# Stick-breaking attention repacked per head pair into two mixed PSUM banks, with merged split and weight buffers and a single broadcast of the row norms

A Trainium2 kernel in Tile, reviewed for correctness before it was run.

## The reference

~~~python
import math
import jax, jax.numpy as jnp
from jax import lax
import numpy as np
D_MODEL = 1024
BATCH = 1
SEQ = 256
DEPTH = 2
HEAD_DIM = 64
MEM_HEADS = 4
MEM_WIDTH = MEM_HEADS * HEAD_DIM
SB_HEADS = (D_MODEL - MEM_WIDTH) // (2 * HEAD_DIM)
MOBA_HEADS = SB_HEADS
SB_WIDTH = SB_HEADS * HEAD_DIM
MOBA_WIDTH = MOBA_HEADS * HEAD_DIM
MIX_WIDTH = SB_WIDTH + MOBA_WIDTH + MEM_WIDTH
IN_COLS = 4 * SB_WIDTH + 4 * MOBA_WIDTH + 2 * MEM_WIDTH
MEM_LEN = 256
SB_BLOCK = 128
MOBA_BLOCK = 256
MOBA_TOPK = 3
MOBA_Q_CHUNK = 64
ROPE_THETA = 500000.0
ROPE_DIMS = HEAD_DIM // 4
NORM_EPS = 1e-6
NEG_INF = -1e30
kernel_name = "hybrid_stickbreak_moba_memxattn"
def rms_norm(x, g):
    xf = x.astype(jnp.float32)
    y = xf * lax.rsqrt(jnp.mean(xf * xf, axis=-1, keepdims=True) + NORM_EPS)
    return (y * g.astype(jnp.float32)).astype(x.dtype)
def split_heads(t, n_heads):
    b, s, _ = t.shape
    return t.reshape(b, s, n_heads, HEAD_DIM).transpose(0, 2, 1, 3)
def merge_heads(t):
    b, h, s, d = t.shape
    return t.transpose(0, 2, 1, 3).reshape(b, s, h * d)
def partial_rotary(t, pos):
    half = ROPE_DIMS // 2
    inv_freq = jnp.float32(ROPE_THETA) ** (-jnp.arange(half, dtype=jnp.float32) * 2.0 / ROPE_DIMS)
    ang = pos.astype(jnp.float32)[:, None] * inv_freq[None, :]
    cos, sin = jnp.cos(ang), jnp.sin(ang)
    tf = t.astype(jnp.float32)
    x1, x2, rest = tf[..., :half], tf[..., half:ROPE_DIMS], tf[..., ROPE_DIMS:]
    out = jnp.concatenate([x1 * cos - x2 * sin, x2 * cos + x1 * sin, rest], axis=-1)
    return out.astype(t.dtype)
def stick_breaking_attention(q, k, v):
    T = q.shape[2]
    scale = HEAD_DIM ** -0.5
    outs = []
    for i in range(T // SB_BLOCK):
        q0, q1 = i * SB_BLOCK, (i + 1) * SB_BLOCK
        qb = q[:, :, q0:q1]
        kb, vb = k[:, :, :q1], v[:, :, :q1]
        z = jnp.einsum('bhqd,bhkd->bhqk', qb, kb, preferred_element_type=jnp.float32) * scale
        past = jnp.arange(q1)[None, :] < jnp.arange(q0, q1)[:, None]
        log_beta = jax.nn.log_sigmoid(z)
        log_one_minus = jnp.where(past, log_beta - z, 0.0)
        later = lax.cumsum(log_one_minus, axis=3, reverse=True) - log_one_minus
        w = jnp.where(past, jnp.exp(log_beta + later), 0.0)
        outs.append(jnp.einsum('bhqk,bhkd->bhqd', w.astype(v.dtype), vb))
    return jnp.concatenate(outs, axis=2)
def moba_attention(q, k, v):
    B, H, T, dh = q.shape
    n_blk = -(-T // MOBA_BLOCK)
    Tp = n_blk * MOBA_BLOCK
    pad = [(0, 0), (0, 0), (0, Tp - T), (0, 0)]
    kp, vp = jnp.pad(k, pad), jnp.pad(v, pad)
    kblk = kp.reshape(B, H, n_blk, MOBA_BLOCK, dh)
    vblk = vp.reshape(B, H, n_blk, MOBA_BLOCK, dh)
    kmean = jnp.mean(kblk.astype(jnp.float32), axis=3)
    topk = min(MOBA_TOPK, n_blk - 1)
    scale = dh ** -0.5
    bi = jnp.arange(B)[:, None, None, None]
    hi = jnp.arange(H)[None, :, None, None]
    def chunk(ci):
        c0 = ci * MOBA_Q_CHUNK
        qc = lax.dynamic_slice_in_dim(q, c0, MOBA_Q_CHUNK, axis=2)
        t_pos = c0 + jnp.arange(MOBA_Q_CHUNK)
        own = c0 // MOBA_BLOCK
        own_start = own * MOBA_BLOCK
        k_own = lax.dynamic_slice_in_dim(kp, own_start, MOBA_BLOCK, axis=2)
        v_own = lax.dynamic_slice_in_dim(vp, own_start, MOBA_BLOCK, axis=2)
        s_own = jnp.einsum('bhqd,bhkd->bhqk', qc, k_own, preferred_element_type=jnp.float32) * scale
        causal = (own_start + jnp.arange(MOBA_BLOCK))[None, :] <= t_pos[:, None]
        s_own = jnp.where(causal, s_own, NEG_INF)
        if topk > 0:
            gate = jnp.einsum('bhqd,bhnd->bhqn', qc.astype(jnp.float32), kmean)
            gate = jnp.where(jnp.arange(n_blk) < own, gate, -jnp.inf)
            _, sel = lax.top_k(gate, topk)
            sel_valid = sel < own
            k_sel = kblk[bi, hi, sel]
            v_sel = vblk[bi, hi, sel]
            s_sel = jnp.einsum('bhqd,bhqnkd->bhqnk', qc, k_sel, preferred_element_type=jnp.float32) * scale
            s_sel = jnp.where(sel_valid[..., None], s_sel, NEG_INF)
            s_sel = s_sel.reshape(B, H, MOBA_Q_CHUNK, topk * MOBA_BLOCK)
            p = jax.nn.softmax(jnp.concatenate([s_sel, s_own], axis=-1), axis=-1)
            p_sel = p[..., :topk * MOBA_BLOCK].reshape(B, H, MOBA_Q_CHUNK, topk, MOBA_BLOCK)
            p_own = p[..., topk * MOBA_BLOCK:]
            o = (jnp.einsum('bhqnk,bhqnkd->bhqd', p_sel.astype(v.dtype), v_sel)
                 + jnp.einsum('bhqk,bhkd->bhqd', p_own.astype(v.dtype), v_own))
        else:
            p_own = jax.nn.softmax(s_own, axis=-1)
            o = jnp.einsum('bhqk,bhkd->bhqd', p_own.astype(v.dtype), v_own)
        return o
    outs = lax.map(chunk, jnp.arange(T // MOBA_Q_CHUNK))
    return outs.transpose(1, 2, 0, 3, 4).reshape(B, H, T, dh)
def memory_attention(q, mk, mv):
    s = jnp.einsum('bhqd,bhmd->bhqm', q, mk, preferred_element_type=jnp.float32) * (HEAD_DIM ** -0.5)
    p = jax.nn.softmax(s, axis=-1)
    return jnp.einsum('bhqm,bhmd->bhqd', p.astype(mv.dtype), mv)
def setup_inputs(seed: int = 0) -> dict:
    key = jax.random.key(seed)
    ks = jax.random.split(key, 8)
    x = jax.random.normal(ks[0], (BATCH, SEQ, D_MODEL), jnp.float32)
    mem = jax.random.normal(ks[1], (BATCH, MEM_LEN, D_MODEL), jnp.float32)
    norm_g = 1.0 + 0.02 * jax.random.normal(ks[2], (DEPTH, D_MODEL), jnp.float32)
    w_in = jax.random.normal(ks[3], (DEPTH, D_MODEL, IN_COLS), jnp.float32) * D_MODEL ** -0.5
    mem_norm_g = 1.0 + 0.02 * jax.random.normal(ks[4], (DEPTH, D_MODEL), jnp.float32)
    w_mem_kv = jax.random.normal(ks[5], (DEPTH, D_MODEL, 2 * MEM_WIDTH), jnp.float32) * D_MODEL ** -0.5
    w_out = jax.random.normal(ks[6], (DEPTH, MIX_WIDTH, D_MODEL), jnp.float32) * MIX_WIDTH ** -0.5
    final_norm_g = 1.0 + 0.02 * jax.random.normal(ks[7], (D_MODEL,), jnp.float32)
    return {"x": x, "mem": mem, "norm_g": norm_g, "w_in": w_in, "mem_norm_g": mem_norm_g,
            "w_mem_kv": w_mem_kv, "w_out": w_out, "final_norm_g": final_norm_g}
def reference(x, mem, norm_g, w_in, mem_norm_g, w_mem_kv, w_out, final_norm_g):
    T = x.shape[1]
    pos = jnp.arange(T)
    widths = [SB_WIDTH] * 4 + [MOBA_WIDTH] * 4 + [MEM_WIDTH] * 2
    split_at = np.cumsum(widths)[:-1].tolist()
    for layer in range(DEPTH):
        h = rms_norm(x, norm_g[layer])
        proj = jnp.einsum('btd,dc->btc', h, w_in[layer])
        sb_q, sb_k, sb_v, sb_g, mb_q, mb_k, mb_v, mb_g, mem_q, mem_g = jnp.split(proj, split_at, axis=-1)
        o_sb = stick_breaking_attention(split_heads(sb_q, SB_HEADS), split_heads(sb_k, SB_HEADS),
                                        split_heads(sb_v, SB_HEADS))
        o_sb = merge_heads(o_sb) * jax.nn.silu(sb_g)
        q_mb = partial_rotary(split_heads(mb_q, MOBA_HEADS), pos)
        k_mb = partial_rotary(split_heads(mb_k, MOBA_HEADS), pos)
        o_mb = moba_attention(q_mb, k_mb, split_heads(mb_v, MOBA_HEADS))
        o_mb = merge_heads(o_mb) * jax.nn.silu(mb_g)
        m = rms_norm(mem, mem_norm_g[layer])
        mkv = jnp.einsum('bmd,dc->bmc', m, w_mem_kv[layer])
        mk, mv = jnp.split(mkv, 2, axis=-1)
        o_mem = memory_attention(split_heads(mem_q, MEM_HEADS), split_heads(mk, MEM_HEADS),
                                 split_heads(mv, MEM_HEADS))
        o_mem = merge_heads(o_mem) * jax.nn.silu(mem_g)
        mixed = jnp.concatenate([o_sb, o_mb, o_mem], axis=-1)
        x = x + jnp.einsum('btc,cd->btd', mixed, w_out[layer])
    return rms_norm(x, final_norm_g)
_drawn_inputs = setup_inputs
def setup_inputs(seed=0):
    import zlib
    import numpy as np
    out = dict(_drawn_inputs(seed))
    spreads = {}
    factors = {'norm_g': 5.072, 'mem_norm_g': 8.0, 'final_norm_g': 2.868}
    for name, (base, spread) in spreads.items():
        noise = np.random.default_rng([zlib.crc32(name.encode()), seed]).standard_normal(out[name].shape)
        drawn = base * np.exp(spread * noise) if base else spread * noise
        out[name] = __import__('jax').numpy.asarray(drawn.astype(out[name].dtype))
    for name, factor in factors.items():
        out[name] = (out[name] * factor).astype(out[name].dtype)
    return out
~~~

## The kernel before

This version passed the check below.

Parts that the change does not touch are left out, as marked.

~~~python
from contextlib import ExitStack
import concourse.bass as bass
import concourse.tile as tile
from concourse import mybir
from concourse._compat import with_exitstack
F32 = mybir.dt.float32
FR = mybir.dt.float32r
BF = mybir.dt.bfloat16
AF = mybir.ActivationFunctionType
OP = mybir.AluOpType
AX = mybir.AxisListType
PSUM = bass.MemoryType.PSUM
DEPTH = 2
D = 1024
KT = 8
SBH = 6
MEMH = 4
EPS = 1e-6
CH = 768
COLS = {"sb_qk": (0, 768), "sb_q": (0, 384), "sb_k": (384, 384), "sb_v": (768, 384), "sb_g": (1152, 384),
        "mb_q": (1536, 384), "mb_k": (1920, 384), "mb_v": (2304, 384), "mb_g": (2688, 384),
        "mem_q": (3072, 256), "mem_g": (3328, 256)}
LEAD = 7
RAW = 5
KORD = (0, 1, 2, 3, 4, 5, 6, 7)
LAT_SAME, LAT_CROSS = 130.0, 240.0
PE_LATE = 100.0
NORM_LATE = 1800.0
DG_LATE = 400.0
P_H0 = -8
P_RX = 1
P_M0 = 12
P_RM = 12
P_M1 = 4
URG = 2
X67_AT = 5
CST_AT = 9
X0_AT = 8
X1_AT = 14
DMA_GBS = 380.0
SP_ISSUE = 450.0
DMA_LAT = 2200.0
DMA_GBS_1K = 300.0
TRIP_LAT = 3500.0
MEM_AT = 1
ORDER = (["sb_qk", "mb_k", "mb_q", "mb_g", "mk", "mv", "mem_q", "sb_v", "sb_g", "mb_v", "mem_g"],
         ["mk", "mv", "mb_g", "mb_q", "mb_k", "mem_q", "sb_k", "sb_g", "sb_q", "mem_g", "sb_v", "mb_v"])
GATES = {"sb_g": ((0, 1, 2),), "mb_g": ((0, 1, 2),), "mem_g": ((0,), (1,))}
HOLD = 12000.0
HALVES = [("F", 0, "mem", 0), ("F", 0, "mem", 1), ("F", 1, "mem", 0)]
CROWD = 2
SPARE1 = 3
SPARE2 = 2
DVE_HI = 400.0
SLACK_PE = 60.0
SLACK = 120.0
# ... lines 57 to 70 left out
class Sched:
    def __init__(self):
# ... lines 73 to 75 left out
        self.cur = None
    def spawn(self, gen, prio, t=0.0):
        k = Task(gen, prio)
        k.t = k.t0 = t
# ... lines 80 to 93 left out
    def mark(self, name):
        self.ready[name] = self.cur.t + LAT_CROSS
    def free(self, tag, buf):
        self.res[tag].items.append((self.cur.t + LAT_CROSS, None, buf))
    def _avail(self, k, eng):
# ... lines 99 to 139 left out
    def run(self):
        while self.tasks:
# ... lines 142 to 154 left out
            assert cands, [(k.gen.__name__, k.req) for k in self.tasks]
            s0, _, eng0, _ = min(cands, key=lambda c: (c[0], c[1]))
            slack = SLACK_PE if eng0 == "pe" else SLACK
            cands = [c for c in cands if c[2] == eng0 and c[0] <= s0 + slack]
            if eng0 == "pe":
                cands = self._by_form(cands)
            _, _, eng, k = min(cands, key=lambda c: (c[1], c[0]))
            if eng == "pe":
                self.form = k.req.get("form", "full")
                self.held.pop(k, None)
            t = self._avail(k, eng)
            bufs = []
            for tag in k.req.get("alloc", ()):
                b = self.res[tag].best()
                self.res[tag].items.remove(b)
                bufs.append(b[2])
            k.t0 = t
            self._step(k, (eng, bufs))
@with_exitstack
def hybrid_trunk(ctx: ExitStack, tc: tile.TileContext, x, mem, norm_g, w_in, w_mem_kv, w_out,
                 final_norm_g, xT, memT, gcols, consts, out):
    nc = tc.nc
    cpool = ctx.enter_context(tc.tile_pool(name="const", bufs=1))
    ppool = ctx.enter_context(tc.tile_pool(name="psum", bufs=1, space=PSUM))
    ctx.enter_context(tc.manual_schedule())
    S = Sched()
    nc.scalar.preload_act_table_set("natural_log_exp_and_others")
    def is_psum(ap):
        return ap.tensor.name.startswith("bank")
    mode = {"m": None}
    def pe_mode(m, dt=None):
        full = (128, 128)
        if mode["m"] in (m, None):
            c = 0.0
        elif mode["m"] == full:
            c = 145.0
        else:
            c = 110.0 if dt == BF else 205.0
        mode["m"] = m
        return c
    def mm(out, lhsT, rhs, start, stop, **kw):
        n = _free(rhs)
        half = lhsT.shape[0] == 64 or out.shape[0] == 64
        if lhsT.dtype == FR:
            c = max(60.0, n * 0.4167 + 13.0)
        elif lhsT.dtype == BF:
            c = max(28.0, n * 0.44)
        else:
            c = max(110.0, n * 1.667 + 10.0)
        nc.tensor.matmul(out, lhsT=lhsT, rhs=rhs, start=start, stop=stop, **kw)
        m = (lhsT.shape[0], out.shape[0])
        S.op("pe", (0.5 * c if half else c) + pe_mode(m, lhsT.dtype))
    def tr(out, in_, idt):
        nc.tensor.transpose(out, in_, idt)
        S.op("pe", 109.0 + pe_mode((128, 128)))
    def act(out, in_, func=AF.Copy, **kw):
        c = 0.833 * _free(in_) + (50.0 if is_psum(in_) else 93.0)
        for a in ("scale", "bias"):
            if a in kw and not isinstance(kw[a], float):
                c += 93.0
        if "accum_out" in kw:
            c += 93.0
        if func == AF.Copy and not kw:
            nc.scalar.copy(out, in_)
        else:
            nc.scalar.activation(out, in_, func, **kw)
        S.op("act", c)
    def tt(out, a, b, op):
        nc.vector.tensor_tensor(out, a, b, op=op)
        S.op("dve", 1.0417 * _free(out) + 69.0)
    def stt(out, a, s, b, op0, op1):
        nc.vector.scalar_tensor_tensor(out, a, s, b, op0=op0, op1=op1)
        S.op("dve", 1.0417 * _free(out) + (69.0 if isinstance(s, float) else 130.0))
    def ts(out, a, s, op=OP.mult):
        nc.vector.tensor_scalar(out, a, s, None, op0=op)
        S.op("dve", 1.0417 * _free(out) + 65.0)
    def copy(out, in_, eng):
        if eng == "act":
            act(out, in_)
# ... lines 234 to 236 left out
    def R(*eng, **kw):
        kw["eng"] = [e if isinstance(e, tuple) else (e, 0.0) for e in eng]
        return kw
    def sb(name, shape, dt=F32):
        return cpool.tile(shape, dt, name=name)
    xs = sb("xs", [128, 2, D])
    cst = sb("cst", [128, 512])
    gc = sb("gc", [128, 32])
    smask = sb("smask", [128, 128])
    cmask = sb("cmask", [128, 256])
    negT = sb("negT", [128, 128], FR)
    negone = sb("negone", [128, 128], FR)
    junk = sb("junk", [128, 512], BF)
    gb = sb("gb", [128, D])
    uT = sb("uT", [128, KT, 256])
    Tb = [sb(f"T{i}", [128, KT, 512], FR) for i in range(2)]
    Ts = [(T[:, :, 0:256], T[:, :, 256:512], T) for T in Tb]
    mxhi = sb("mxhi", [128, KT, 256], FR)
    mxlo = sb("mxlo", [128, KT, 256], FR)
    qs = {n: sb(n + "_q", [128, c, 256]) for n, c in (("sb", 3), ("mem", 2))}
    ks = {n: sb(n + "_k", [128, c, 256]) for n, c in (("sb", 3), ("mem", 2))}
    qs["mb"], ks["mb"] = uT[:, 0:3, :], uT[:, 3:6, :]
    vv = {n: sb(n, [128, 2, h, d]) for n, h, d in (("sb_v", 6, 64), ("mb_v", 6, 64), ("mv", 4, 64))}
    gT = sb("gT", [128, KT, 256])
    S.res["ev"] = Res([sb(f"ev{i}", [128, 256]) for i in range(3)])
    raws = [sb(f"raw{i}", [128, CH]) for i in range(RAW)]
    both = [sb(f"hl{i}", [128, 2, CH], FR) for i in range(LEAD)]
    his, los = [b[:, 0, :] for b in both], [b[:, 1, :] for b in both]
    S.res["bank"] = Res([ppool.tile([128, 512], F32, name=f"bank{i}") for i in range(8)])
    S.res["a"] = Res([sb(f"a{i}", [128, 384]) for i in range(3)])
    S.res["w"] = Res([sb(f"w{i}", [128, 512]) for i in range(4)])
    S.res["ah"] = Res([(sb(f"ah{i}", [128, 384], FR), sb(f"al{i}", [128, 384], FR)) for i in range(2)])
    S.res["wT"] = Res([sb(f"wT{i}", [128, 384]) for i in range(5)])
    S.res["D"] = Res([sb(f"D{i}", [128, 1024]) for i in range(2)])
    S.res["F0"], S.res["F1"] = Res([]), Res([])
    dpool = ctx.enter_context(tc.tile_pool(name="turn", bufs=1, space=bass.MemoryType.DRAM))
    S.res["Z"] = Res([dpool.tile([128, 1024], F32, name=f"Z{i}") for i in range(3)])
    S.res["ga"] = Res([sb(f"ga{i}", [128, 768]) for i in range(2)])
    S.res["rn"] = Res([(sb(f"rn{i}", [128, 384]), sb(f"ru{i}", [128, 96])) for i in range(2)])
    S.res["st"] = Res([sb(f"st{i}", [128, 4]) for i in range(8)])
    dg = sb("dg", [128, 2, 128], FR)
    rcx = sb("rcx", [128, 4])
    rcm = sb("rcm", [128, 4])
    rbx = sb("rbx", [128, 256])
    rbm = sb("rbm", [128, 256])
    ss = {(l, t): sb(f"ss{l}{t}", [128, 8]) for l in range(DEPTH + 2) for t in range(2)}
    ident = cst[:, 0:128]
    cosr = cst[:, 128:320].rearrange("p (t h d) -> p t h d", t=2, h=6)
    nsin = cst[:, 320:416].rearrange("p (t h d) -> p t h d", t=2, h=6)
    psin = cst[:, 416:512].rearrange("p (t h d) -> p t h d", t=2, h=6)
    dma_t = {"t": 500.0}
    def queue(nbytes, run, now):
        dma_t["t"] = max(dma_t["t"], now) + nbytes / (DMA_GBS if run > 1024 else DMA_GBS_1K)
        return dma_t["t"] + DMA_LAT
    def dma(dst, src, name=None, q=None, now=0.0):
        (q or nc.sync).dma_start(dst, src)
        if q is None:
            S.T["sp"] = max(S.T["sp"], now) + SP_ISSUE
        t = queue(_free(dst) * 4 * dst.shape[0], dst.shape[-1] * 4, now)
        if name:
            S.ready[name] = t
    class Piece:
        def __init__(self, name, layer, src, width):
            self.name, self.layer, self.width, self.src = name, layer, width, src
            self.nk = CH // width
            self.kord = KORD if name[:2] == "wo" else tuple(range(KT))
            self.kmap = {}
        def loc(self, k, col):
            c, j, o = [e for e in self.kmap[k] if e[0] <= col][-1]
            return j, o + col - c
    order = []
    for l in range(DEPTH):
# ... lines 309 to 426 left out
    def tr_k(p, X, c, acc, k):
# ... lines 428 to 430 left out
        if last:
            mm(acc[:, 256:512], lo[:, o:o + 128], X[0][:, k, :], False, False)
        mm(acc, hi[:, o:o + 128], X[2][:, k, :], k == 0, last)
        if not last:
            mm(acc[:, 256:512], lo[:, o:o + 128], X[0][:, k, :], False, False)
    def wneed(p, k, col=0):
        j = p.loc(k, col)[0]
        prog["cur"] = max(prog["cur"], j)
        return [("hi", j), ("lo", j)]
    def release(p, k):
        for _, j, _ in p.kmap[k]:
            if chunks[j][1][-1] == k:
                S.mark(("free", j))
    def nat_unit(p, X, t, acc, xneed, i0=0, i1=KT, seeded=False):
        for i in range(i0, i1):
            k = p.kord[i]
            yield R("pe", need=wneed(p, k) + xneed(k) + ["seeded"] * (seeded and i == 0))
            nat_k(p, X, t, acc, k, i == 0 and not seeded, i == KT - 1)
            if t == 1:
                release(p, k)
    def tr_unit(p, X, c, acc, xneed, last):
        for k in range(KT):
            yield R("pe", need=wneed(p, k, c * 128) + xneed(k))
            tr_k(p, X, c, acc, k)
            if last:
                release(p, k)
    def stat_block(src, sst, i, n):
        act(junk[:, :src.shape[-1]], src, AF.Square, scale=1.0 / 32, accum_out=sst[:, i:i + 1])
        if i < n - 1:
            yield R("dve")
            nc.vector.tensor_scalar(sst[:, 4 + i:5 + i], sst[:, i:i + 1], 1.0,
                                    sst[:, 3 + i:4 + i] if i else EPS, op0=OP.mult, op1=OP.add)
            S.op("dve", 75.0)
    def rstd(sst, n, r):
        yield R("act")
        act(r, sst[:, n - 1:n], AF.Ln, bias=sst[:, 2 + n:3 + n])
        yield R("act")
        act(r, r, AF.Exp, scale=-0.5)
    def row_stats(l, t, src, key, rc, rb):
        for i in range(2):
            yield R("act", need=[(key, t)])
            yield from stat_block(src[:, i * 512:(i + 1) * 512], ss[l, t], i, 2)
        if key == "mem":
            if t == 0:
                dma(gb, mem_r[:, 1, :], ("mem", 1), now=S.cur.t)
            else:
                bcast_row(norm_g[1], ("gb", 0))
        yield from rstd(ss[l, t], 2, rc[:, t:t + 1])
        yield R("dve", need=["cst"])
        ts(dg[:, 0, :], ident, rc[:, t:t + 1])
        yield R("dve")
        stt(dg[:, 1, :], ident, rc[:, t:t + 1], dg[:, 0, :].bitcast(F32), OP.mult, OP.subtract)
        _, (pt,) = yield R("pe", alloc=["bank"], need=["setup0"], late=DG_LATE)
        mm(pt[:, :128], negone, dg[:, 0, :], True, False)
        mm(pt[:, :128], negone, dg[:, 1, :], False, True)
        yield R("dve")
        ts(rb[:, t * 128:(t + 1) * 128], pt[:, :128], -1.0)
        S.free("bank", pt)
        yield R("dve")
        ts(rc[:, 2 + t:3 + t], rc[:, t:t + 1], 0.125)
        S.mark((key, "rows", t))
    def rows_done(key, name):
        yield R("dve", need=[(key, "rows", 0), (key, "rows", 1)])
        S.mark(name)
    def rows_task(l, src, key, name, rc, rb):
        for t in range(2):
            yield from row_stats(l, t, src(t), key, rc, rb)
        S.mark(name)
    def norm_task(l, t, H, done):
        src = xs[:, t, :]
        r = ss[l, t][:, 7:8]
        yield from rstd(ss[l, t], 3, r)
        for q in range(2):
            s = slice(q * 512, (q + 1) * 512)
            _, (w,) = yield R("dve", need=[("gb", 0)], alloc=["w"])
            stt(w, src[:, s], r, gb[:, s], OP.mult, OP.mult)
            _, (pt,) = yield R("pe", alloc=["bank"], late=NORM_LATE)
            for i in range(4):
                tr(pt[:, i * 128:(i + 1) * 128], w[:, i * 128:(i + 1) * 128], ident)
            S.free("w", w)
            pv = pt.rearrange("p (k c) -> p k c", k=4)
            o_hi = H[0][:, q * 4:q * 4 + 4, t * 128:(t + 1) * 128]
            o_lo = H[1][:, q * 4:q * 4 + 4, t * 128:(t + 1) * 128]
            yield R("act")
            act(o_hi, pv)
            yield R("dve")
            tt(o_lo, pv, o_hi.bitcast(F32), OP.subtract)
            S.free("bank", pt)
            S.mark(done + (q,))
        S.mark(done)
# ... lines 521 to 525 left out
    def scale_lo(src, need, col, H, done):
        for k in range(KT):
            yield R("dve", need=[done + ("hi", k)] + [("hi", 0)] * (k == 0))
            stt(H[1][:, k, :], src[:, k, :], gc[:, col + k:col + k + 1], H[0][:, k, :].bitcast(F32),
                OP.mult, OP.subtract)
            S.mark(done + (k,))
    def scale_task(src, need, col, H, done, prio):
        S.spawn(scale_hi(src, need, col, H, done), prio, S.cur.t)
        S.spawn(scale_lo(src, need, col, H, done), prio, S.cur.t)
    def load_memT(l):
        for q in range(4):
            dma(uT[:, q * 2:q * 2 + 2, :], memT_r[:, q * 2:q * 2 + 2, :], ("memT", l, 2 * q), now=S.cur.t)
            S.ready["memT", l, 2 * q + 1] = S.ready["memT", l, 2 * q]
    wTs, scs, sps, ws, Fs, ropes = {}, {}, {}, {}, {}, {}
    turn, place = {"sb": 0, "w": 0}, {}
    HCOL = {"sb": 0, "mb": 384, "mem": 768}
    VN = {"sb": "sb_v", "mb": "mb_v", "mem": "mv"}
    def move(out, src, scale=1.0):
        fast = 0.52 if not is_psum(src) else 1.04
        e, _ = yield R(("act", 0.833 * _free(src)), ("dve", fast * _free(src)))
        if e == "act":
            if isinstance(scale, float) and scale == 1.0:
                act(out, src)
            else:
                act(out, src, AF.Copy, scale=scale)
        elif isinstance(scale, float) and scale == 1.0:
            copy(out, src, "dve")
        else:
            ts(out, src, scale)
    def pair_scores(l, kind, c):
        qn, kn = {"sb": ("sb_q", "sb_k"), "mem": ("mem_q", "mk"), "mb": ("mb_q", "mb_k")}[kind]
        _, sc = yield R("pe", need=["setup", (qn, l, c), (kn, l, c)], alloc=["bank", "bank"],
                      spare=SPARE1, spare2=SPARE2, form="row")
        if kind == "mem":
            regs = [(slice(0, 256), slice(0, 128), slice(0, 256)), (slice(256, 512), slice(128, 256), slice(0, 256))]
        elif kind == "sb":
            regs = [(slice(0, 256), slice(0, 128), slice(0, 256)), (slice(256, 384), slice(128, 256), slice(128, 256))]
        else:
            regs = [(slice(0, 128), slice(0, 128), slice(0, 128)), (slice(128, 384), slice(128, 256), slice(0, 256))]
        st, mv_ = (ks[kind], qs[kind]) if kind == "sb" else (qs[kind], ks[kind])
        for j, (o, a, b) in enumerate(regs):
            for h in range(2):
                r = slice(h * 64, h * 64 + 64)
                out, rhs = sc[h][:, o], mv_[r, c, b]
                if kind == "mb":
                    rhs = mv_.rearrange("p c x -> p (c x)").rearrange("p (i t c a) -> p c t i a", i=4, t=2, c=3)[r, c, 0:1 + j]
                    out = out.rearrange("p (t i a) -> p t i a", i=4, a=32)
                mm(out, st[r, c, a], rhs, j == 0, j == 1)
        if kind != "sb":
            place[l, kind, c] = len(place)
        for h in range(2):
            S.mark(("qkdone", l, kind, 2 * c + h))
            scs[l, kind, 2 * c + h] = sc[h]
    def sb_head(l, h):
        yield R("dve", need=[("qkdone", l, "sb", h)])
        zb = scs.pop((l, "sb", h))
        z = zb[:, :384]
        zd = zb.rearrange("p (j c) -> p j c", c=256)[:, :, 0:128]
        tt(zd, zd, smask.unsqueeze(1).broadcast_to([128, 2, 128]), OP.add)
        _, (a,) = yield R("act", alloc=["a"])
        act(a, z, AF.Abs)
        yield R("act")
        act(a, a, AF.Exp, scale=-1.0)
        yield R("act")
        act(a, a, AF.Ln, bias=1.0)
        yield R("dve")
        stt(a, z, 0.0, a, OP.max, OP.add)
        e, (hl,) = yield R(("act", 320.0), ("dve", 200.0), alloc=["ah"], cond=lambda: 3 * l + h // 2 <= turn["sb"])
        copy(hl[0], a, e)
        yield R("dve")
        tt(hl[1], a, hl[0].bitcast(F32), OP.subtract)
        S.free("a", a)
        S.mark(("sp", l, h))
        sps[l, h] = (z, hl)
        yield R("act", need=[("sums", l, h // 2)])
        _, (wT,) = yield R("act", alloc=["wT"])
        act(wT[:, :384], z, AF.Exp)
        S.free("bank", zb)
        S.ready["wT", l, "sb", h] = S.cur.t + LAT_CROSS
        wTs[l, "sb", h] = wT
    def pair_sums(l, c):
        yield R("pe", need=[("sp", l, 2 * c), ("sp", l, 2 * c + 1)])
        zs = [sps.pop((l, 2 * c + b)) for b in range(2)]
        for z, hl in zs:
            for x in hl:
                mm(z[:, 0:384], negT, x, False, False, skip_group_check=True)
        for z, hl in zs:
            for i, x in enumerate(hl):
                mm(z[:, 128:256], negone, x[:, 256:384], False, i == 1, skip_group_check=True)
            S.free("ah", hl)
        turn["sb"] += 1
        S.mark(("sums", l, c))
    def soft_head(l, h, kind):
        mb = kind == "mb"
        reg = [(0, 128), (128, 384)] if mb else [(0, 256), (256, 512)]
        if mb:
            _, (st, w) = yield R("dve", alloc=["st", "w"], need=[("qkdone", l, kind, h)],
                                 cond=lambda: place[l, kind, h // 2] <= turn["w"] + 1)
            sc = scs.pop((l, kind, h))
            for t, (r0, r1) in enumerate(reg):
                nc.vector.tensor_tensor_reduce(w[:, r0:r1], sc[:, r0:r1], cmask[:, 256 - r1 + r0:256], -1.0, 3.0e38,
                                               OP.add, OP.min, st[:, t:t + 1])
                S.op("dve", 1.0417 * (r1 - r0) + 69.0)
                if t == 0:
                    yield R("dve")
            S.free("bank", sc)
            yield R("act")
            for t, (r0, r1) in enumerate(reg):
                act(w[:, r0:r1], w[:, r0:r1], AF.Exp, scale=-1.0, bias=st[:, t:t + 1], accum_out=st[:, 2 + t:3 + t])
        else:
            _, (st,) = yield R("dve", alloc=["st"], need=[("qkdone", l, kind, h)])
            sc = scs.pop((l, kind, h))
            for t, (r0, r1) in enumerate(reg):
                nc.vector.tensor_reduce(st[:, t:t + 1], sc[:, r0:r1], axis=AX.X, op=OP.max, negate=True)
                S.op("dve", 1.0417 * (r1 - r0) + 65.0)
                if t == 0:
                    yield R("dve")
            _, (w,) = yield R("act", alloc=["w"], cond=lambda: place[l, kind, h // 2] <= turn["w"] + 1)
            for t, (r0, r1) in enumerate(reg):
                act(w[:, r0:r1], sc[:, r0:r1], AF.Exp, bias=st[:, t:t + 1], accum_out=st[:, 2 + t:3 + t])
            S.free("bank", sc)
        yield R("dve")
        nc.vector.reciprocal(st[:, 0:2], st[:, 2:4])
        S.op("dve", 81.0)
        yield R("dve")
        for t, (r0, r1) in enumerate(reg):
            ts(w[:, r0:r1], w[:, r0:r1], st[:, t:t + 1])
        S.free("st", st)
        S.mark(("w", l, kind, h))
        ws[l, kind, h] = w
    def pair_turn(l, kind, c):
        n = 3 if kind == "mb" else 4
        e = 64 * n
        D = None
        for b in range(2):
            h = 2 * c + b
            _, bufs = yield R("dve", need=[("w", l, kind, h)], alloc=[] if b else ["D"])
            D = D or bufs[0]
            w = ws.pop((l, kind, h))
            o = D[:, :4 * e].rearrange("p (j m r) -> p m j r", j=4, r=32)[:, b * n:(b + 1) * n]
            nc.vector.transpose(o, w[:, :n * 128].rearrange("p (m j r) -> p m j r", j=4, r=32))
            S.op("dve", 1.0417 * n * 128 + 65.0)
            S.free("w", w)
        turn["w"] += 1
        F = yield from trip(D, None, e, ("F", l, kind, c), alloc=["F%d" % l])
        Fs[l, kind, c] = F
    def pair_task(l, kind, c):
        vn = VN[kind]
        V = vv[vn]
        k = HCOL[kind] // 128 + c
        if kind == "sb":
            need = [("wT", l, kind, 2 * c), ("wT", l, kind, 2 * c + 1)]
        else:
            need = [("F", l, kind, c)]
        _, (o,) = yield R("pe", alloc=["bank"], spare=1, form="col", crowd=1 if kind == "mem" and c == 1 else CROWD,
                          need=need + [(vn, l)])
        n = 3 if kind == "mb" else 4
        if kind == "sb":
            w2 = [wTs.pop((l, kind, 2 * c + b)) for b in range(2)]
        else:
            F = Fs.pop((l, kind, c))
            Fb = F[:, :256 * n].rearrange("p (i m a) -> p m i a", i=4, a=32)
        for j in range(2):
            q0 = 0 if j == 0 or kind == "mem" else 128
            for b in range(2):
                out = o[b * 64:b * 64 + 64, q0:256]
                if kind == "sb":
                    rhs = w2[b][:, 256 * j:256 * j + 256 - q0]
                else:
                    m0 = b * n + (j if kind == "mem" else 2 * j)
                    st = 2 if kind == "mem" else 1
                    nt = (256 - q0) // 128
                    rhs = Fb[:, m0:m0 + st * (nt - 1) + 1:st]
                    out = out.rearrange("p (t i a) -> p t i a", t=nt, i=4)
                mm(out, V[:, j, 2 * c + b, :], rhs, j == 0, j == 1)
        if kind == "sb":
            for wT in w2:
                S.free("wT", wT)
        else:
            S.free("F%d" % l, F)
        S.mark(("pv", l, kind, c))
        _, (m,) = yield R("dve", need=[("g", l, k)], alloc=["ev"])
        tt(m, o[:, :256], gT[:, k, :], OP.mult)
        S.free("bank", o)
        S.mark(("gm", l, k))
        e, _ = yield R(("act", 306.0), ("dve", 200.0))
        copy(mxhi[:, k, :], m, e)
        yield R("dve")
        tt(mxlo[:, k, :], m, mxhi[:, k, :].bitcast(F32), OP.subtract)
        S.free("ev", m)
        S.mark(("mx", l, k))
    def gate_evac(l, kind, c, acc, group):
        k = HCOL[kind] // 128 + c
        need = [("gm", l - 1, k)] if l else ["rx"]
        yield R("act", need=[n for n in need if n != "rx"])
        act(gT[:, k, :], acc[:, 256:512])
        yield R("dve")
        tt(gT[:, k, :], acc[:, 0:256], gT[:, k, :], OP.add)
        S.free("bank", acc)
        if not l:
            yield R("dve", need=["rx"])
            tt(gT[:, k, :], gT[:, k, :], rbx, OP.mult)
        S.mark(("ge", l, k))
        if c == group[-1]:
            S.spawn(gate_task(l, HCOL[kind] // 128 + group[0], len(group)), 2, S.cur.t)
    def gate_task(l, k, n):
        g = gT[:, k:k + n, :].rearrange("p k c -> p (k c)")
        _, (a,) = yield R("act", alloc=["ga"], need=[("ge", l, k + i) for i in range(n)])
        a0, a = a, a[:, :n * 256]
        act(a, g, AF.Abs)
        yield R("act")
        act(a, a, AF.Exp, scale=-1.0)
        yield R("act")
        act(a, a, AF.Ln, bias=1.0)
        yield R("dve")
        stt(a, g, 0.0, a, OP.min, OP.subtract)
        yield R("act")
        act(a, a, AF.Exp)
        yield R("dve")
        tt(g, g, a, OP.mult)
        S.free("ga", a0)
        for i in range(n):
            S.mark(("g", l, k + i))
    def rope_task(l, name, t, acc, scale):
        _, (rn,) = yield R("act", alloc=["rn"], need=["cst"])
        n, u = rn
        act(n, acc[:, :384], AF.Copy, scale=scale)
# ... lines 753 to 763 left out
    def rope_turn(l, name):
        D = None
        for t in range(2):
            _, bufs = yield R("dve", need=[("rope", l, name, t)], alloc=[] if t else ["D"])
            D = D or bufs[0]
# ... lines 769 to 776 left out
        else:
            F = yield from trip(D, None, 192, ("trip", l, name), alloc=["ga"])
# ... lines 779 to 784 left out
    def trip(D, F, e, name, need=(), alloc=()):
# ... lines 786 to 793 left out
        F = bufs[0] if alloc else F
# ... lines 795 to 804 left out
        return F
    def evac_T(l, name, c, acc, scale, rb, rneed):
        kind = {"sb_q": "sb", "sb_k": "sb", "mem_q": "mem", "mk": "mem"}[name]
        need = [("qkdone", l - 1, kind, h) for h in (2 * c, 2 * c + 1)] if l else []
# ... lines 809 to 843 left out
    def seed_task(acc):
        yield R("dve", need=[("res", 0, 2, 1)])
        copy(acc[:, :256], xs[:, 1, 768:1024], "dve")
        S.mark("seeded")
    def resid_task(l, i, t, acc, w, H):
# ... lines 849 to 851 left out
        else:
            yield R("dve")
            tt(xb, acc[:, :w], xb, OP.add)
            S.free("bank", acc)
        yield R("act")
        yield from stat_block(xb, ss[l, t], i, 3)
        S.mark(("res", l, i, t))
        if l == 1:
            S.spawn(gain_task(i, t, w, xb), 0 if i == 2 else 70, S.cur.t)
        if i == 2 and l == 0:
            S.spawn(norm_task(l, t, H, ("h", 1, t)), 1, S.cur.t)
        elif i == 2:
            S.spawn(out_task(t), 0, S.cur.t)
    def gain_task(i, t, w, src):
        xb = slice(i * 384, i * 384 + w)
        yield R("dve", need=[("gb", 1)])
        tt(xs[:, t, xb], src, gb[:, xb], OP.mult)
        S.mark(("gain", i, t))
    def out_task(t):
        r = ss[1, t][:, 7:8]
        yield from rstd(ss[1, t], 3, r)
        for eng, a, b, q, blocks in (("act", 640, D, nc.scalar, (1, 2)), ("dve", 0, 256, nc.sync, (0,)),
# ... lines 874 to 878 left out
            else:
                ts(s, s, r)
            q.dma_start(out_r[:, t, a:b], s)
    def main():
        hT, mT = Ts
        yield R("dve")
        nc.vector.memset(junk, 0.0)
        S.op("dve", 150.0)
        _, (acc,) = yield R("pe", alloc=["bank"])
        for _ in range(7):
            mm(acc, junk[:, :128], junk, True, True)
        S.free("bank", acc)
        scale_task(uT, ("xT",), 0, hT, ("h", 0), P_H0)
        for t in range(2):
            S.spawn(row_stats(2, t, xs[:, t, :], "x", rcx, rbx), P_RX)
        S.spawn(rows_done("x", "rx"), P_RX)
        def mem_loads():
            load_memT(0)
            dma(gb, mem_r[:, 0, :], ("mem", 0), now=S.cur.t)
            scale_task(uT, ("memT", 0), 16, mT, ("mT", 0), P_M0)
            S.spawn(rows_task(3, lambda t: gb, "mem", "rm", rcm, rbm), P_RM)
        late, given = [], set()
        def late_mem():
            yield R("sp", need=[("qkdone", 0, "mb", h) for h in range(6)])
            load_memT(1)
        S.spawn(late_mem(), 0)
        for l in range(DEPTH):
            rb = rbx if l == 0 else None
            if l == 0:
                def hneed(k):
                    return [("h", 0, k)]
            else:
                def hneed(k):
                    return [("h", 1, 0, k // 4), ("h", 1, 1, k // 4)]
            def mneed(k):
                return [("mT", l, k)]
            def bank():
                _, (acc,) = yield R("pe", alloc=["bank"], spare=0 if "rm" in S.ready else 1)
                return acc
            def T_piece(n, X, nchunk, need, post):
                p = pieces[n, l]
                for c in range(nchunk):
                    acc = yield from bank()
                    yield from tr_unit(p, X, c, acc, need, c == nchunk - 1)
                    S.spawn(post(c, acc), 2, S.cur.t)
            def N_piece(n, X, need, post):
                p = pieces[n, l]
                for t in range(2):
                    acc = yield from bank()
                    yield from nat_unit(p, X, t, acc if n == "mv" else acc[:, :p.width], need)
                    S.spawn(post(t, acc), 2, S.cur.t)
            def rr_(t, q=False):
                if l == 0:
                    return rcx[:, 2 * q + t:2 * q + t + 1]
                return None
            for h in range(SBH):
                S.spawn(sb_head(l, h), 10 + h)
            for h in range(MEMH):
                S.spawn(soft_head(l, h, "mem"), 30 + h)
            for h in range(SBH):
                S.spawn(soft_head(l, h, "mb"), 20 + h)
            for p0, kind, n in ((8, "sb", 3), (18, "mb", 3), (28, "mem", 2)):
                for c in range(n):
                    S.spawn(pair_scores(l, kind, c), p0 + 2)
                    S.spawn(pair_sums(l, c) if kind == "sb" else pair_turn(l, kind, c), p0 + 1)
                    S.spawn(pair_task(l, kind, c), p0)
            if l == 0:
                p = pieces["sb_qk", 0]
                accs = []
                for c in range(6):
                    accs.append((yield from bank()))
                for k in range(KT):
                    if k < 4:
                        groups = [range(3), range(3, 6)] if k < 2 else [range(6)]
                        for g in groups:
# ... lines 954 to 959 left out
                            for w, h, need in steps:
                                prog["cur"] = max(prog["cur"], j)
                                yield R("pe", need=need)
                                for c in g:
                                    half = 256 if w is los or h == 1 else 0
                                    mm(accs[c][:, half:512 if h == 2 else half + 256],
                                       w[j % LEAD][:, o + c * 128:o + c * 128 + 128], hT[h][:, k, :], k == 0 and half == 0, False)
                    else:
                        for c in range(6):
                            yield R("pe", need=wneed(p, k, c * 128) + hneed(k))
                            tr_k(p, hT, c, accs[c], k)
                    release(p, k)
                for c in range(6):
                    S.spawn(evac_T(0, "sb_q" if c < 3 else "sb_k", c % 3, accs[c], 0.125 if c < 3 else 1.0, rbx, "rx"),
                            2, S.cur.t)
            for i, p in enumerate(ORDER[l]):
                if l == 0 and i == MEM_AT:
                    mem_loads()
                if l == 0 and set(ORDER[0][i:]) <= {"mk", "mv"} and not late:
                    late.append(scale_task(uT, ("memT", 1), 24, hT, ("mT", 1), P_M1))
                if p == "sb_q" and l == 1:
                    yield from T_piece(p, hT, 3, hneed, lambda c, acc: evac_T(l, "sb_q", c, acc, 0.125, rb, "rx"))
                elif p == "mk":
                    yield from T_piece("mk", mT, 2, mneed, lambda c, acc: evac_T(l, "mk", c, acc, 1.0, rbm, "rm"))
# ... lines 984 to 1012 left out
            X = (mxhi, mxlo)
# ... lines 1014 to 1040 left out
_INS = ["x", "mem", "norm_g", "w_in", "w_mem_kv", "w_out", "final_norm_g"]
def _constants():
# ... lines 1043 to 1047 left out
    for t in range(2):
# ... lines 1049 to 1051 left out
        c[:, 128 + t * 96:128 + (t + 1) * 96] = np.tile(np.concatenate([cos, cos], 1), (1, 6))
        c[:, 320 + t * 48:320 + (t + 1) * 48] = np.tile(-sin, (1, 6))
        c[:, 416 + t * 48:416 + (t + 1) * 48] = np.tile(sin, (1, 6))
# ... lines 1055 to 1057 left out
def kernel(**inputs):
# ... lines 1059 to 1070 left out
    for name, a in arrays.items():
        args.append(nc.dram_tensor(name, a.shape, mybir.dt.from_np(a.dtype), kind="ExternalInput").ap())
    o = nc.dram_tensor("out_dram", (1, 256, 1024), F32, kind="ExternalOutput").ap()
# ... lines 1074 to 1078 left out
~~~

## The change

The change packs the six 128x128 score blocks of a head pair into two PSUM banks of three slots each. One bank then needs the diagonal mask on every slot and the other on one slot only. The hi/lo split of the softplus goes into one shared `spl` tile, so the cross-block sums of both heads take one wide float32r matmul per split half. The exponentials share one `wT` tile per pair, which lets the first PV matmul of each head stream 256 columns. The row-norm broadcast likewise becomes one 256-column product instead of two 128-column ones, and the scheduler's cost for float32r matmuls is updated.

~~~diff
--- before.py
+++ after.py
@@ -195,9 +195,9 @@
     def mm(out, lhsT, rhs, start, stop, **kw):
         n = _free(rhs)
         half = lhsT.shape[0] == 64 or out.shape[0] == 64
         if lhsT.dtype == FR:
-            c = max(60.0, n * 0.4167 + 13.0)
+            c = max(111.0, n * 0.4167 + (20.0 if n > 384 else 13.0))
         elif lhsT.dtype == BF:
             c = max(28.0, n * 0.44)
         else:
             c = max(110.0, n * 1.667 + 10.0)
@@ -264,18 +264,19 @@
     his, los = [b[:, 0, :] for b in both], [b[:, 1, :] for b in both]
     S.res["bank"] = Res([ppool.tile([128, 512], F32, name=f"bank{i}") for i in range(8)])
     S.res["a"] = Res([sb(f"a{i}", [128, 384]) for i in range(3)])
     S.res["w"] = Res([sb(f"w{i}", [128, 512]) for i in range(4)])
-    S.res["ah"] = Res([(sb(f"ah{i}", [128, 384], FR), sb(f"al{i}", [128, 384], FR)) for i in range(2)])
-    S.res["wT"] = Res([sb(f"wT{i}", [128, 384]) for i in range(5)])
+    spl = sb("spl", [128, 2, CH], FR)
+    S.res["ah0"], S.res["ah1"] = Res([spl[:, :, 0:384]]), Res([spl[:, :, 384:768]])
+    S.res["wT"] = Res([sb(f"wT{i}", [128, 768]) for i in range(2)])
     S.res["D"] = Res([sb(f"D{i}", [128, 1024]) for i in range(2)])
     S.res["F0"], S.res["F1"] = Res([]), Res([])
     dpool = ctx.enter_context(tc.tile_pool(name="turn", bufs=1, space=bass.MemoryType.DRAM))
     S.res["Z"] = Res([dpool.tile([128, 1024], F32, name=f"Z{i}") for i in range(3)])
     S.res["ga"] = Res([sb(f"ga{i}", [128, 768]) for i in range(2)])
     S.res["rn"] = Res([(sb(f"rn{i}", [128, 384]), sb(f"ru{i}", [128, 96])) for i in range(2)])
     S.res["st"] = Res([sb(f"st{i}", [128, 4]) for i in range(8)])
-    dg = sb("dg", [128, 2, 128], FR)
+    dg = sb("dg", [128, 2, 256], FR)
     rcx = sb("rcx", [128, 4])
     rcm = sb("rcm", [128, 4])
     rbx = sb("rbx", [128, 256])
     rbm = sb("rbm", [128, 256])
@@ -475,28 +476,29 @@
                 dma(gb, mem_r[:, 1, :], ("mem", 1), now=S.cur.t)
             else:
                 bcast_row(norm_g[1], ("gb", 0))
         yield from rstd(ss[l, t], 2, rc[:, t:t + 1])
-        yield R("dve", need=["cst"])
-        ts(dg[:, 0, :], ident, rc[:, t:t + 1])
-        yield R("dve")
-        stt(dg[:, 1, :], ident, rc[:, t:t + 1], dg[:, 0, :].bitcast(F32), OP.mult, OP.subtract)
-        _, (pt,) = yield R("pe", alloc=["bank"], need=["setup0"], late=DG_LATE)
-        mm(pt[:, :128], negone, dg[:, 0, :], True, False)
-        mm(pt[:, :128], negone, dg[:, 1, :], False, True)
-        yield R("dve")
-        ts(rb[:, t * 128:(t + 1) * 128], pt[:, :128], -1.0)
+        d = slice(t * 128, t * 128 + 128)
+        yield R("dve", need=["cst"] + ["rx"] * (key == "mem"))
+        ts(dg[:, 0, d], ident, rc[:, t:t + 1])
+        yield R("dve")
+        stt(dg[:, 1, d], ident, rc[:, t:t + 1], dg[:, 0, d].bitcast(F32), OP.mult, OP.subtract)
+        S.mark((key, "rows", t))
+        if key == "x":
+            yield R("dve")
+            ts(rc[:, 2 + t:3 + t], rc[:, t:t + 1], 0.125)
+    def rows_done(key, name, rb):
+        _, (pt,) = yield R("pe", alloc=["bank"], need=["setup0", (key, "rows", 0), (key, "rows", 1)], late=DG_LATE)
+        mm(pt[:, :256], negone, dg[:, 0, :], True, False)
+        mm(pt[:, :256], negone, dg[:, 1, :], False, True)
+        yield R("dve")
+        ts(rb, pt[:, :256], -1.0)
         S.free("bank", pt)
-        yield R("dve")
-        ts(rc[:, 2 + t:3 + t], rc[:, t:t + 1], 0.125)
-        S.mark((key, "rows", t))
-    def rows_done(key, name):
-        yield R("dve", need=[(key, "rows", 0), (key, "rows", 1)])
         S.mark(name)
     def rows_task(l, src, key, name, rc, rb):
         for t in range(2):
             yield from row_stats(l, t, src(t), key, rc, rb)
-        S.mark(name)
+        yield from rows_done(key, name, rb)
     def norm_task(l, t, H, done):
         src = xs[:, t, :]
         r = ss[l, t][:, 7:8]
         yield from rstd(ss[l, t], 3, r)
@@ -535,9 +537,9 @@
     def load_memT(l):
         for q in range(4):
             dma(uT[:, q * 2:q * 2 + 2, :], memT_r[:, q * 2:q * 2 + 2, :], ("memT", l, 2 * q), now=S.cur.t)
             S.ready["memT", l, 2 * q + 1] = S.ready["memT", l, 2 * q]
-    wTs, scs, sps, ws, Fs, ropes = {}, {}, {}, {}, {}, {}
+    wTs, scs, ws, Fs, ropes = {}, {}, {}, {}, {}
     turn, place = {"sb": 0, "w": 0}, {}
     HCOL = {"sb": 0, "mb": 384, "mem": 768}
     VN = {"sb": "sb_v", "mb": "mb_v", "mem": "mv"}
     def move(out, src, scale=1.0):
@@ -558,62 +560,73 @@
                       spare=SPARE1, spare2=SPARE2, form="row")
         if kind == "mem":
             regs = [(slice(0, 256), slice(0, 128), slice(0, 256)), (slice(256, 512), slice(128, 256), slice(0, 256))]
         elif kind == "sb":
-            regs = [(slice(0, 256), slice(0, 128), slice(0, 256)), (slice(256, 384), slice(128, 256), slice(128, 256))]
+            for n, (ba, sa) in enumerate(((0, 1), (1, 0), (0, 1))):
+                for h, u in ((0, ba), (1, sa)):
+                    r = slice(h * 64, h * 64 + 64)
+                    kb = slice(128 * (n == 2), 128 * (n == 2) + 128)
+                    qb = slice(0, 128) if n < 2 and u == 0 else slice(128, 256)
+                    mm(sc[u][:, n * 128:n * 128 + 128], ks["sb"][r, c, kb], qs["sb"][r, c, qb], n == 0, n == 2)
+            scs[l, "sb", c] = sc
+            for h in range(2):
+                S.mark(("qkdone", l, kind, 2 * c + h))
+            return
         else:
             regs = [(slice(0, 128), slice(0, 128), slice(0, 128)), (slice(128, 384), slice(128, 256), slice(0, 256))]
-        st, mv_ = (ks[kind], qs[kind]) if kind == "sb" else (qs[kind], ks[kind])
+        st, mv_ = qs[kind], ks[kind]
         for j, (o, a, b) in enumerate(regs):
             for h in range(2):
                 r = slice(h * 64, h * 64 + 64)
                 out, rhs = sc[h][:, o], mv_[r, c, b]
                 if kind == "mb":
                     rhs = mv_.rearrange("p c x -> p (c x)").rearrange("p (i t c a) -> p c t i a", i=4, t=2, c=3)[r, c, 0:1 + j]
                     out = out.rearrange("p (t i a) -> p t i a", i=4, a=32)
                 mm(out, st[r, c, a], rhs, j == 0, j == 1)
-        if kind != "sb":
-            place[l, kind, c] = len(place)
+        place[l, kind, c] = len(place)
         for h in range(2):
             S.mark(("qkdone", l, kind, 2 * c + h))
             scs[l, kind, 2 * c + h] = sc[h]
-    def sb_head(l, h):
-        yield R("dve", need=[("qkdone", l, "sb", h)])
-        zb = scs.pop((l, "sb", h))
+    def sb_unit(l, c, u):
+        yield R("dve", need=[("qkdone", l, "sb", 2 * c)])
+        zb = scs[l, "sb", c][u]
         z = zb[:, :384]
-        zd = zb.rearrange("p (j c) -> p j c", c=256)[:, :, 0:128]
-        tt(zd, zd, smask.unsqueeze(1).broadcast_to([128, 2, 128]), OP.add)
+        if u:
+            tt(zb[:, 256:384], zb[:, 256:384], smask, OP.add)
+        else:
+            zd = z.rearrange("p (j c) -> p j c", c=128)
+            tt(zd, zd, smask.unsqueeze(1).broadcast_to([128, 3, 128]), OP.add)
         _, (a,) = yield R("act", alloc=["a"])
         act(a, z, AF.Abs)
         yield R("act")
         act(a, a, AF.Exp, scale=-1.0)
         yield R("act")
         act(a, a, AF.Ln, bias=1.0)
         yield R("dve")
         stt(a, z, 0.0, a, OP.max, OP.add)
-        e, (hl,) = yield R(("act", 320.0), ("dve", 200.0), alloc=["ah"], cond=lambda: 3 * l + h // 2 <= turn["sb"])
-        copy(hl[0], a, e)
-        yield R("dve")
-        tt(hl[1], a, hl[0].bitcast(F32), OP.subtract)
+        e, (hl,) = yield R(("act", 320.0), ("dve", 200.0), alloc=[f"ah{u}"], cond=lambda: 3 * l + c <= turn["sb"])
+        copy(hl[:, 0], a, e)
+        yield R("dve")
+        tt(hl[:, 1], a, hl[:, 0].bitcast(F32), OP.subtract)
         S.free("a", a)
-        S.mark(("sp", l, h))
-        sps[l, h] = (z, hl)
-        yield R("act", need=[("sums", l, h // 2)])
-        _, (wT,) = yield R("act", alloc=["wT"])
-        act(wT[:, :384], z, AF.Exp)
+        S.mark(("sp", l, c, u))
+        yield R("act", need=[("sums", l, c)])
+        act(wTs[l, "sb", c][:, 384 * u:384 * u + 384], z, AF.Exp)
         S.free("bank", zb)
-        S.ready["wT", l, "sb", h] = S.cur.t + LAT_CROSS
-        wTs[l, "sb", h] = wT
+        S.ready["wT", l, "sb", c, u] = S.cur.t + LAT_CROSS
     def pair_sums(l, c):
-        yield R("pe", need=[("sp", l, 2 * c), ("sp", l, 2 * c + 1)])
-        zs = [sps.pop((l, 2 * c + b)) for b in range(2)]
-        for z, hl in zs:
-            for x in hl:
-                mm(z[:, 0:384], negT, x, False, False, skip_group_check=True)
-        for z, hl in zs:
-            for i, x in enumerate(hl):
-                mm(z[:, 128:256], negone, x[:, 256:384], False, i == 1, skip_group_check=True)
-            S.free("ah", hl)
+        _, (wT,) = yield R("pe", need=[("sp", l, c, 0), ("sp", l, c, 1)], alloc=["wT"])
+        wTs[l, "sb", c] = wT
+        zs = scs.pop((l, "sb", c))
+        for u in range(2):
+            for i in range(2):
+                mm(zs[u][:, 0:384], negT, spl[:, i, 384 * u:384 * u + 384], False, u == 0 and i == 1,
+                   skip_group_check=True)
+        for i in range(2):
+            mm(zs[1][:, 0:256], negone, spl[:, i].rearrange("p (s c) -> p s c", c=128)[:, 2:6:3], False, i == 1,
+               skip_group_check=True)
+        for u in range(2):
+            S.free(f"ah{u}", spl[:, :, 384 * u:384 * u + 384])
         turn["sb"] += 1
         S.mark(("sums", l, c))
     def soft_head(l, h, kind):
         mb = kind == "mb"
@@ -673,35 +686,39 @@
         vn = VN[kind]
         V = vv[vn]
         k = HCOL[kind] // 128 + c
         if kind == "sb":
-            need = [("wT", l, kind, 2 * c), ("wT", l, kind, 2 * c + 1)]
+            need = [("wT", l, kind, c, 0), ("wT", l, kind, c, 1)]
         else:
             need = [("F", l, kind, c)]
         _, (o,) = yield R("pe", alloc=["bank"], spare=1, form="col", crowd=1 if kind == "mem" and c == 1 else CROWD,
                           need=need + [(vn, l)])
         n = 3 if kind == "mb" else 4
         if kind == "sb":
-            w2 = [wTs.pop((l, kind, 2 * c + b)) for b in range(2)]
+            wT = wTs.pop((l, kind, c))
+            ws3 = wT.rearrange("p (s c) -> p s c", c=128)
         else:
             F = Fs.pop((l, kind, c))
             Fb = F[:, :256 * n].rearrange("p (i m a) -> p m i a", i=4, a=32)
         for j in range(2):
             q0 = 0 if j == 0 or kind == "mem" else 128
             for b in range(2):
                 out = o[b * 64:b * 64 + 64, q0:256]
                 if kind == "sb":
-                    rhs = w2[b][:, 256 * j:256 * j + 256 - q0]
+                    if j:
+                        rhs = ws3[:, 5 - 3 * b]
+                    else:
+                        rhs = ws3[:, b:5 - b:4 - 2 * b]
+                        out = out.rearrange("p (t c) -> p t c", t=2)
                 else:
                     m0 = b * n + (j if kind == "mem" else 2 * j)
                     st = 2 if kind == "mem" else 1
                     nt = (256 - q0) // 128
                     rhs = Fb[:, m0:m0 + st * (nt - 1) + 1:st]
                     out = out.rearrange("p (t i a) -> p t i a", t=nt, i=4)
                 mm(out, V[:, j, 2 * c + b, :], rhs, j == 0, j == 1)
         if kind == "sb":
-            for wT in w2:
-                S.free("wT", wT)
+            S.free("wT", wT)
         else:
             S.free("F%d" % l, F)
         S.mark(("pv", l, kind, c))
         _, (m,) = yield R("dve", need=[("g", l, k)], alloc=["ev"])
@@ -890,9 +907,9 @@
         S.free("bank", acc)
         scale_task(uT, ("xT",), 0, hT, ("h", 0), P_H0)
         for t in range(2):
             S.spawn(row_stats(2, t, xs[:, t, :], "x", rcx, rbx), P_RX)
-        S.spawn(rows_done("x", "rx"), P_RX)
+        S.spawn(rows_done("x", "rx", rbx), P_RX)
         def mem_loads():
             load_memT(0)
             dma(gb, mem_r[:, 0, :], ("mem", 0), now=S.cur.t)
             scale_task(uT, ("memT", 0), 16, mT, ("mT", 0), P_M0)
@@ -930,10 +947,11 @@
             def rr_(t, q=False):
                 if l == 0:
                     return rcx[:, 2 * q + t:2 * q + t + 1]
                 return None
-            for h in range(SBH):
-                S.spawn(sb_head(l, h), 10 + h)
+            for c in range(3):
+                for u in range(2):
+                    S.spawn(sb_unit(l, c, u), 10 + 2 * c + u)
             for h in range(MEMH):
                 S.spawn(soft_head(l, h, "mem"), 30 + h)
             for h in range(SBH):
                 S.spawn(soft_head(l, h, "mb"), 20 + h)
~~~

## The check

The check is the build for the chip, then a run in the instruction-level simulator with its race detector on. The run must end, and the outputs must be finite and agree with the reference within bounds. The ways it can end:

A. it passes
B. a data race: two accesses to the same memory (SBUF, PSUM or DRAM) that nothing orders, a PSUM bank conflict among them
C. a semaphore race: a wait that different increments can meet, or an increment or clear that is not ordered with a wait and can change what the wait sees
D. deadlock or hang: instructions wait on each other for ever, whether the build finds the cycle, the simulator stops, or the run times out
E. NaN or inf turns up in an output or on the way
F. wrong values: finite, but they differ from the reference by more than the check allows
G. a read of memory that was never written or still holds another tile's data, or an access out of bounds
H. the build refuses the kernel: no space, an operand or instruction that the hardware rules do not allow, or a check of the builder such as low-precision accumulation
I. the chip stops the program with an error

## The review, before the run

**Slot layout (highest risk).** Call the pair's heads A (h=0) and B (h=1), with blocks named key-block then query-block. Three places must agree on where each block lives.

Writer, `enumerate(((0, 1), (1, 0), (0, 1)))` with `for h, u in ((0, ba), (1, sa))`:
- n=0: A goes to bank 0 with queries 0:128 (A00). B goes to bank 1 with queries 128:256 (B01).
- n=1: A goes to bank 1 (A01). B goes to bank 0 (B00).
- n=2, key block 1: A goes to bank 0 (A11). B goes to bank 1 (B11).

Bank 0 is [A00, B00, A11] and bank 1 is [B01, A01, B11]. `sb_unit` writes unit u to columns 384u of `spl` and `wT`, so slots 0..5 are A00, B00, A11, B01, A01, B11.

Masking agrees: unit 0 masks all three slots and unit 1 masks 256:384.

`pair_sums` adds `[:, 2:6:3]`, which is slots 2 and 5 (A11, B11), onto `zs[1][:, 0:256]`, which is (B01, A01). B01 therefore receives A's block-1 sum and A01 receives B's. The correct pairing needs slot 2 = B11 and slot 5 = A11.

`pair_task` with j=0: `ws3[:, b:5 - b:4 - 2 * b]` gives slots 0,4 for A and 1,3 for B, which is correct.

`pair_task` with j=1: `ws3[:, 5 - 3 * b]` gives slot 5 (B11) for A and slot 2 (A11) for B. Each head's V block 1 is multiplied by the other head's weights.

Both readers assume n=2 is `(1, 0)`; the writer has `(0, 1)`. Nothing downstream swaps the heads back: `V[:, j, 2 * c + b, :]` and `o[b * 64:...]` both use b as the true head.

**Size of the error.** Every stick-breaking head is wrong for queries 129..255 in both layers. The norm gains are about 5, so v and the gates are large beside the residual, and no sensible tolerance hides this. The values stay finite: each exponent is still z minus its own softplus minus non-negative terms, so it is at most zero.

**PSUM flags.** Each score bank gets one `start` at n=0. Later slots find cleared bits and overwrite. The sums then accumulate where all 384 columns have their bits set. The DVE mask write does not change those bits, as the Trainium skill page on PSUM states.

**Row tiles.** The issue order of banks is 0,1,1,0,0,1 with alternating row halves. Adjacent matmuls from different row tiles therefore target one bank (n=0 B, then n=1 A). The PSUM page calls simultaneous access of that kind a collision. They are one engine's in-order writes to disjoint columns, so a race report is possible but less likely than a wrong result.

**Shapes.** The `negone` product has a 2-D output of 256 columns and a [128, 2, 128] moving operand. The counts agree; a strict builder could object, since the other 3-D operands rearrange the output.

**Buffers.** `ah0` and `ah1` are disjoint column halves of `spl`. They are freed after the sums and gated by `3 * l + c <= turn["sb"]`. `wT` has two slots, taken in `pair_sums` and freed in `pair_task`. Pair 2 waits for pair 0's PV while holding two of eight banks, so there is no cycle. The `wT` ready keys match their needs.

**Row norms.** `dg` has separate halves per t. The mem pass waits for `"rx"`, which follows the x product. `rbx` gets all 256 columns before `"rx"`. The x scaling by 0.125 now comes after the `rows` mark, but it is ready before the broadcast's PE and DVE steps, at the same priority. The shown uses of the scaled columns read only `rcx`.

**Space.** `spl` equals the old `ah` total, `wT` shrinks by 384 floats per partition and `dg` grows by 256, so it fits.

The least trusted place is the third tuple in `pair_scores` against `2:6:3` and `5 - 3 * b`.

A 3%, B 4%, C 1%, D 2%, E 1%, F 83%, G 1%, H 4%, I 1%.

Forecast: F

## The result

The version failed with a data race.

~~~text
PsumBankConflict: PSUM bank conflict (core 0): PE WRITE(bank4_105) and the earlier PE WRITE(bank4_105) both use PSUM bank 4, partitions 0-31, and nothing orders them: the earlier instruction is PE instruction #189 and engine PE is only synchronized with PE instructions through #163. PSUM collision: two Tensor Engine matmuls from different row tiles (stationary operands at SBUF partitions 64 and 0, tiling mode 64x128) write the same PSUM bank quadrant (partitions 0-127 and 0-127) without ordering. The PE array runs different row tiles of one tiling mode concurrently; on trn2 this is NRT error 1004 (PSUM_COLLISION) at 4 or more fp32 columns per matmul and silently wrong sums at 1-2 columns. Order the two with a semaphore wait, or put them on different banks. (neuron-cc's scheduler fences such pairs, in a pass concourse does not run; Tile serializes the accesses to each PSUM bank.)
Prior Instruction I-487 :  PE Matmult out=[dt.float32@bank4_105_set:[[512, 128], [1, 128]]] in=[dt.float32@sb_q_78_set+49280:[[768, 64], [1, 128]], dt.float32@sb_k_80_set+49152:[[768, 64], [1, 128]]] start_tensor_calc=True stop_tensor_calc=False tile_size=(64, 128) tile_position=(64, 0) 
Current Instruction I-488 :  PE Matmult out=[dt.float32@bank4_105_set+128:[[512, 128], [1, 128]]] in=[dt.float32@sb_q_78_set+128:[[768, 64], [1, 128]], dt.float32@sb_k_80_set:[[768, 64], [1, 128]]] start_tensor_calc=False stop_tensor_calc=False tile_size=(64, 128) tile_position=(0, 0) 
~~~

## Why

**Fault.** The new `sb` branch of `pair_scores` lets both heads of a pair write the same PSUM bank:

`for n, (ba, sa) in enumerate(((0, 1), (1, 0), (0, 1))):`
`for h, u in ((0, ba), (1, sa)):`

Head h has its keys and queries on partitions `slice(h * 64, h * 64 + 64)`, so h also fixes the row tile of the PE array. The six matmuls are issued as follows:

- n=0: h0 to `sc[0]`, h1 to `sc[1]`
- n=1: h0 to `sc[1]`, h1 to `sc[0]`
- n=2: h0 to `sc[0]`, h1 to `sc[1]`

The second and third matmuls write one bank from row tiles 64 and 0. The fourth and fifth do the same in the other bank.

**The message is the first of these pairs.** I-487 reads `sb_q` at 49280 = 64·768 + 128, which is partition 64, queries 128:256. It writes bank 4 at column 0 with `start_tensor_calc=True`. That is c=0, n=0, h=1, u=1.

I-488 reads `sb_q` at 128, which is partition 0, the same queries. It writes the bank at column 128. That is c=0, n=1, h=0, u=1.

Nothing stands between the two `mm` calls. The checker says PE is synchronized only through #163, while the earlier write is #189. The columns are disjoint, but the rule goes by bank and quadrant. Program order on PE does not count, because different row tiles run concurrently.

**Why the earlier version passed.** It wrote `sc[h][:, o]`, so within `pair_scores` each score bank received writes from one row half only. The `mem` and `mb` branches still do that. In `pair_sums` the stationary operand has 128 partitions, so those matmuls are not row tiles. The changes to `dg`, `rows_done`, the `mm` cost and the buffer pools have nothing to do with this pair.

**A second fault, by arithmetic only (not run).** The slots are A00, B00, A11, B01, A01, B11. `[:, 2:6:3]` adds A11's sum to B01 and B11's to A01. `ws3[:, 5 - 3 * b]` gives each head the other head's block-1 weights. Making the third tuple `(1, 0)` would correct both, but I-487 and I-488 would stay exactly as they are. The run stopped before any outputs were compared, so it neither confirms nor refutes this.

**Repair.** None is shown. One that keeps the packing (not run) has three parts:

- Issue all three h=0 matmuls, then make PE wait on a semaphore raised by the last of them, then issue the three h=1 matmuls.
- Put the start flag on the first matmul issued into each bank and the stop flag on the last. Bank 1's first write would then be A01 rather than B01.
- Set the third tuple to `(1, 0)` for the values.

The wait would cure the collision rather than hide it, since the two row tiles could no longer overlap.

The other way (not run) is to give each head its own bank again and put the old indices back in `sb_unit`, `pair_sums` and `pair_task`. That needs no wait but gives up the mixed packing.

**Not settled.** The evidence does not show how such a wait would be expressed under `tc.manual_schedule()`, or what it would cost. It also does not show whether anything later in the run would fail.

## On a chip

Yes, it would probably do harm: the PSUM page of the Trainium skill reports that two TensorE writes from different row tiles of one tiling mode into one bank and quadrant raise error 1004 at four or more fp32 columns, and these matmuls write 128. The tool message says the same; this kernel itself was not run on a chip.

## The review in hindsight

The review found the colliding pair and then set it aside. It wrote "Adjacent matmuls from different row tiles therefore target one bank (n=0 B, then n=1 A)", the very pair the tool reported.

The step that went wrong is "They are one engine's in-order writes to disjoint columns, so a race report is possible but less likely". It assumed, without checking, that issue order and separate columns keep two PE writes apart. The PSUM page it had just cited measures exactly this case and guards by bank and quadrant, not by address. In-order start and completion do not stop two row tiles from overlapping. In the code, the old `sc[h]` kept one row half per bank, and the new loop crosses them with no wait between the calls.

It also did not weigh which failure comes first. The race detector objects while the kernel runs, whereas wrong values appear only when the outputs are compared. Even with the swapped slots taken as certain, B had to come ahead of F.

The slot arithmetic itself holds against the code, though the run stopped before it could be tested.

## What to carry to other kernels

When a change repacks matmul outputs into shared PSUM banks, list for each bank the start partitions of every stationary operand that writes it. Operands of 64 or fewer rows starting at different partitions can be different row tiles, which can run concurrently even when issued one after another. Disjoint columns and PE program order do not separate them; check that such writes go to different banks or quadrants, or that a semaphore wait that covers the earlier matmul's completion or an explicit PE drain stands between them. When a version has two faults, the one detected during execution is reported before any comparison of outputs.
